# A change to a kernel

A Trainium2 kernel in Tile. Each change is traced through the code before it is run; then its result is given, and at the end why.

## The inputs

From the reference program:

~~~python
D_MODEL = 1024
BATCH = 1
SEQ = 512
DEPTH = 2
MIX_WIDTH = D_MODEL
POOL_WIDTH = MIX_WIDTH // 4
POOL_WINDOWS = (2, 4, 8, 16)
POOL_GROUPS = len(POOL_WINDOWS)
POOL_GROUP_DIM = POOL_WIDTH // POOL_GROUPS
HEAD_DIM = 64
ATTN_WIDTH = MIX_WIDTH - POOL_WIDTH
N_HEADS = ATTN_WIDTH // HEAD_DIM
DILATED_PATTERNS = ((128, 1), (512, 4), (2048, 16))
ROPE_THETA = 500000.0
ROPE_DIM = HEAD_DIM // 4
D_FF = 2816
IN_PROJ_WIDTH = POOL_WIDTH + 3 * ATTN_WIDTH
NORM_EPS = 1e-6
MASK_VALUE = -1e30
DEPTH_2 = 1
D_MIX = D_MODEL
D_A = D_MIX // 2
D_B = D_MIX - D_A
H_A = D_A // HEAD_DIM
H_B = D_B // HEAD_DIM
N_KV = 2
GQA = H_B // N_KV
D_KV = N_KV * HEAD_DIM
CHUNK = 128
CMP_BLOCK = 32
CMP_STRIDE = 16
CMP_HIDDEN = 256
SEL_BLOCK = 64
N_SELECT = 16
WINDOW = 512
Q_BLOCK = 128
N_GATES = 3
D_IN = 2 * D_A + D_B + 6 * D_KV + N_GATES * H_B
D_FF_2 = int(math.ceil(8 * D_MODEL / 3 / 256)) * 256
EPS = 1e-6
NEG = -1e30
FORCE = 1e4
_first_inputs = second_inputs
def setup_inputs(seed=0):
    out = dict(first_inputs(seed))
    for name, value in second_inputs(seed + 1).items():
        if name != "x":
            out[name + "_2"] = value
    return out
def setup_inputs(seed=0):
    import zlib
    import numpy as np
    out = dict(_drawn_inputs(seed))
    spreads = {}
    factors = {}
    for name, (base, spread) in spreads.items():
        noise = np.random.default_rng([zlib.crc32(name.encode()), seed]).standard_normal(out[name].shape)
        drawn = base * np.exp(spread * noise) if base else spread * noise
        out[name] = __import__('jax').numpy.asarray(drawn.astype(out[name].dtype))
    for name, factor in factors.items():
        out[name] = (out[name] * factor).astype(out[name].dtype)
    return out
~~~

## The kernel

This version passes the check below. Parts that the changes do not touch are left out, as marked.

~~~python
# ... lines 1 to 3 stand in the diff
F32 = mybir.dt.float32
F32R = mybir.dt.float32r
I32 = mybir.dt.int32
AF = mybir.ActivationFunctionType
ALU = mybir.AluOpType
AX = mybir.AxisListType
P = 128
S = 512
D = 1024
KC = D // P
# ... lines 14 to 19 stand in the diff
GAINS = (
    ("ffn1_norm", 0), ("ffn1_norm", 1), ("mix_norm", 0), ("mix_norm", 1),
    ("ffn2_norm", 0), ("ffn2_norm", 1), ("final_norm", None), ("norm_mix_w_2", 0),
    ("norm_ffn_w_2", 0), ("final_norm_w_2", None),
)
G_FFN1, G_MIX, G_FFN2, G_FIN, G_MIX2, G_FFN3, G_FIN2, G_AB, G_PROD = 0, 2, 4, 6, 7, 8, 9, 10, 11
# ... lines 26 to 37 left out
def constants():
    c = np.zeros((P, C_N), np.float32)
    p = np.arange(P)
    c[:, C_ID : C_ID + P] = np.eye(P)
    d = np.abs(p[:, None] - (np.arange(896)[None] - 384))
    m = (d <= 64).astype(int) + ((d % 4 == 0) & (d <= 256)) + (d % 16 == 0)
    c[:, C_BIAS : C_BIAS + 896] = np.where(m > 0, -np.log(np.maximum(m, 1)), -NEG)
    c[:, C_CAUS + 384 : C_CAUS + 512] = np.where(p[None] <= p[:, None], 0.0, -NEG)
    t = np.arange(S).reshape(TC, P).T[:, :, None]
    n = np.arange(32)
    c[:, C_CMP : C_CMP + 128] = np.where((16 * n + 31 <= t) & (n < 31), 0.0, -NEG).reshape(P, 128)
    c[:, C_ROWOK : C_ROWOK + 4] = (t[:, :, 0] >= 31)
    c[:, C_TRIL : C_TRIL + P] = p[:, None] <= p[None]
    for ch in range(2):
        for half in range(2):
            w = 2 << (2 * ch + half)
            rows = slice(64 * half, 64 * half + 64)
            pos = np.arange(S)
            cnt = np.minimum(pos + w - 1 - w // 2, S - 1) - np.maximum(pos - w // 2, 0) + 1
            ratio = w / cnt
            c[rows, C_EDGE + 16 * ch : C_EDGE + 16 * ch + 8] = ratio[:8]
            c[rows, C_EDGE + 16 * ch + 8 : C_EDGE + 16 * ch + 16] = ratio[-8:]
            c[rows, C_INVW + ch] = 1.0 / w
    c[:, C_FREQ : C_FREQ + 8] = np.float32(500000.0) ** (-np.arange(0, 16, 2, dtype=np.float32) / np.float32(16))
# ... lines 62 to 75 stand in the diff
            yield _u(w, k0, 4, c0, 256)
# ... lines 77 to 83 stand in the diff
        q, k, v = (w[:, 256 + 768 * j : 1024 + 768 * j] for j in range(3))
        yield from wide_units(q[:, :512])
        yield from wide_units(k[:, :512])
        yield _u(w, 0, 8, 0, P)
        yield _u(w, 0, 8, P, P)
        yield from wide_units(v[:, :512])
        for m in (q, k, v):
            yield _u(m, 0, 4, 512, 256)
            yield _u(m, 4, 4, 512, 256)
        yield from out_units(i["w_out"][l])
        yield from ffn_units(i["ffn2_w_gate"][l], i["ffn2_w_up"][l], i["ffn2_w_down"][l])
    w = i["w_in_2"][0]
    q = _by_kv(w[:, 1024:1536])
    for j in range(4):
        yield _u(q, 0, 8, j * P, P)
    for c0 in (1536, 1664, 1792, 2048):
        yield _u(w, 0, 8, c0, P)
    v = np.concatenate([w[:, 1920:2048], w[:, 2176:2328]], 1)
    for k0, nk in ((0, 3), (3, 3), (6, 2)):
        yield _u(v, k0, nk, 0, 280)
    for n in "kv":
        for k0 in range(0, 16, 4):
            yield _u(i[f"cmp_{n}_w1_2"][0], k0, 4, 0, 256)
    for c0 in (512, 768, 0, 256):
        yield _u(w, 0, 4, c0, 256)
        yield _u(w, 4, 4, c0, 256)
# ... lines 110 to 115 stand in the diff
    arrays = {}
    arrays["xT"] = i["x"][0].T.reshape(KC, P, S).transpose(1, 0, 2)
    arrays["pos"] = i["positions"][0].reshape(TC, P).T
    arrays["consts"] = constants()
    g = [np.asarray(i[n] if l is None else i[n][l]).reshape(KC, P).T for n, l in GAINS]
    a, b = i["out_norm_a_w_2"][0].reshape(4, P).T, _by_kv(i["out_norm_b_w_2"][0][None])[0].reshape(4, P).T
    arrays["gains"] = np.stack(g + [np.concatenate([a, b], 1)], 1)
    z = [i[f"cmp_pos_{n}_2"][0].reshape(16, 2, HD).transpose(1, 2, 0).reshape(P, 16) for n in "kv"]
    arrays["cmp_pos"] = np.stack(z, 1)
    z = [i[f"cmp_{n}_w2_2"][0].reshape(2, P, HD).transpose(1, 0, 2) for n in "kv"]
    arrays["cmp_w2"] = np.stack([np.concatenate([w, w], 2) for w in z], 1)
    arrays["ws"] = i["gmlp_ws_2"][0].transpose(2, 0, 1)
# ... lines 128 to 134 stand in the diff
    arrays["w"] = w
# ... lines 136 to 156 stand in the diff
        x = [keep.tile([P, S], F32, name=f"x{c}") for c in range(KC)]
        consts = keep.tile([P, C_KEEP], F32, name="consts")
        gains = keep.tile([P, NG * KC], F32, name="gains")
        ones = keep.tile([P, 1], F32, name="ones")
        G.memset(ones, 1.0)
        warm = keep.tile([P, 1], F32, name="warm")
        cos = keep.tile([P, TC, 8], F32, name="cos")
        sin = keep.tile([P, TC, 2, 8], F32, name="sin")
        ACT.activation(warm, ones, AF.Silu)
        nc.sync.dma_start(gains[:, : G_PROD * KC], A["gains"].rearrange("p a b -> p (a b)"))
# ... lines 167 to 203 stand in the diff
            PE.matmul(o, w[1], xx[0], start=False, stop=stop)
        def cut(hl, *ix):
            return hl[0][ix], hl[1][ix]
        pair = {}
        sums = {}
        def pair_tile(c):
            return (
                keep.tile([P, S], F32R, name=f"yh{c}", tag=f"yh{c}"),
                keep.tile([P, S], F32R, name=f"yl{c}", tag=f"yl{c}"),
            )
# ... lines 214 to 224 stand in the diff
            split_to(new_pair(c), src, g)
        def split_to(dst, src, g):
            h, l = dst
            ACT.activation(h, src, AF.Copy, scale=g)
            V.scalar_tensor_tensor(l, src, g, h.bitcast(F32), op0=ALU.mult, op1=ALU.subtract)
        def square(src, first, eng=G, on_vector=False):
            if first:
                sums["s"] = small.tile([P, S], F32, name="ss", tag="ss", bufs=1)
                ACT.activation(sums["s"], src, AF.Square)
            else:
                sq = small.tile([P, S], F32, name="sq", tag="sq", bufs=2)
                if on_vector:
                    V.tensor_mul(sq, src, src)
                else:
                    ACT.activation(sq, src, AF.Square)
                eng.tensor_add(sums["s"], sums["s"], sq)
        def rsqrt(r, v):
            n = r.shape[1]
            it = small.tile([P, 8], I32, name="rsi", tag="rsi")
            t = small.tile([P, 8], F32, name="rst", tag="rst")
            it, t = it[:, :n], t[:, :n]
            V.tensor_scalar(it, v.bitcast(I32), 1, None, op0=ALU.logical_shift_right)
            V.tensor_scalar(r.bitcast(I32), it, -1, 0x5F3759DF, op0=ALU.mult, op1=ALU.add)
            for _ in range(3):
                V.tensor_mul(t, r, r)
                V.scalar_tensor_tensor(t, t, -0.5, v, op0=ALU.mult, op1=ALU.mult)
                V.scalar_tensor_tensor(r, t, 1.5, r, op0=ALU.add, op1=ALU.mult)
        def row_factor(s, n, name):
            o = tbank("tst")
            for i in range(TC):
                PE.matmul(o[:, i : i + 1], s[:, i * P : (i + 1) * P], ones, start=True, stop=True)
            v = small.tile([P, TC], F32, name="rv", tag="rv")
            V.tensor_scalar(v, o[:, :TC], 1.0 / n, EPS, op0=ALU.mult, op1=ALU.add)
            r = small.tile([P, TC], F32, name=name, tag="rfac", bufs=6)
            rsqrt(r, v)
            return r
        def spread_out(r):
            o = tbank("tbc")
            for i in range(TC):
                PE.transpose(o[:, i * P : (i + 1) * P], r[:, i : i + 1].to_broadcast([P, P]), ident)
            return o
        def spread(r, b=None):
            o = spread_out(r)
            if b is None:
                b = small.tile([P, S], F32, name="rbc", tag="rbc", bufs=1)
            ACT.copy(b, o)
            return b
        def two_first(n_mid, mid=None, late=None):
            u = [unit(), unit()]
            o = [bank(), bank()]
            def mm(j, k):
                mm3(o[j], cut(u[j], slice(None), slice(k * P, (k + 1) * P)), pair[k], k == 0, k == KC - 1)
            for k in range(KC - 1):
                mm(0, k)
            got = mid() if mid else None
            for k in range(KC - 1):
                mm(1, k)
            got2 = late(got) if late else got
            mm(0, KC - 1)
            mm(1, KC - 1)
            return o, got2
        def one():
            u = unit()
            o = bank()
# ... lines 289 to 328 stand in the diff
            for k0 in range(0, KC, kper):
                u = unit()
                for k in range(k0, min(k0 + kper, KC)):
                    c0 = (k - k0) * ncol
                    for t in range(TC):
                        tok = slice(t * P, (t + 1) * P)
                        mm3(o[t][:, :ncol], cut(pair[k], slice(None), tok),
                            cut(u, slice(None), slice(c0, c0 + ncol)), k == 0, k == KC - 1)
                if k0 == 0 and after_first:
                    got = after_first()
                if between:
                    between()
            return (o, got) if after_first else o
        rope = {}
        def rope_tables():
            with tc.tile_pool(name="rope", bufs=1) as pool:
                pi = pool.tile([P, TC], I32, name="pi")
                nc.sync.dma_start(pi, A["pos"])
                pf = pool.tile([P, TC], F32, name="pf")
                V.tensor_copy(pf, pi)
                ang = pool.tile([P, TC, 8], F32, name="ang")
                V.tensor_tensor(ang, pf.unsqueeze(2).to_broadcast([P, TC, 8]),
                                consts[:, C_FREQ : C_FREQ + 8].unsqueeze(1).to_broadcast([P, TC, 8]), op=ALU.mult)
                n = pool.tile([P, TC, 8], F32, name="n")
                two_pi = 2 * np.pi
                rest, cw = two_pi, []
                for bits in (9, 10, 11):
                    e = 2.0 ** (bits - 1 - np.floor(np.log2(rest)))
                    cw.append(np.floor(rest * e) / e)
                    rest -= cw[-1]
                cw.append(float(np.float32(rest)))
                def reduce(a, unit_, shift):
                    V.tensor_scalar(n, a, float(1 / (two_pi * unit_)), shift, op0=ALU.mult, op1=ALU.add)
                    V.tensor_scalar(n, n, 12582912.0, None, op0=ALU.add)
                    V.tensor_scalar(n, n, -12582912.0, None, op0=ALU.add)
                    for c in cw:
                        V.scalar_tensor_tensor(a, n, float(-c * unit_), a, op0=ALU.mult, op1=ALU.add)
                reduce(ang, 1024.0, 0.0)
                angc = pool.tile([P, TC, 8], F32, name="angc")
                V.tensor_copy(angc, ang)
                reduce(ang, 1.0, 0.0)
                reduce(angc, 1.0, 0.25)
                V.tensor_scalar(angc, angc, float(np.pi / 2), None, op0=ALU.add)
                top = float(np.nextafter(np.float32(np.pi), np.float32(0)))
                for t in (ang, angc):
                    V.tensor_scalar(t, t, top, -top, op0=ALU.min, op1=ALU.max)
                ACT.activation(cos, angc, AF.Sin)
                ACT.activation(sin[:, :, 1, :], ang, AF.Sin)
                V.tensor_scalar(sin[:, :, 0, :], sin[:, :, 1, :], -1.0, None, op0=ALU.mult)
                rope["cos"], rope["sin"] = cos, sin
# ... lines 379 to 385 left out
        def fill_k(k, src, copy=V.tensor_copy):
# ... lines 387 to 417 left out
        def narrow(xn, evac):
            us = [unit(), unit()]
# ... lines 420 to 433 left out
        def mix(l, nxt):
            with tc.tile_pool(name="mix", bufs=2) as pool:
# ... lines 436 to 442 left out
                def stage(w, o, t, r):
# ... lines 444 to 447 left out
                    b = pool.tile([P, 8, 2, 8], F32, name="rb", tag="rb", bufs=1)[:, :n]
                    cs = rope["cos"][:, t, :].unsqueeze(1).to_broadcast([P, n, 8])
                    sn = rope["sin"][:, t]
                    x1, x2 = v[:, :, 0:8], v[:, :, 8:16]
# ... lines 452 to 470 left out
                    pw = small.tile([P, S], F32, name="sq", tag="sq", bufs=2)[:, : 2 * P].rearrange("p (a b) -> p a b", a=2)
# ... lines 472 to 483 left out
                def pool_sums(vp, ch):
                    acc, got = vp, []
                    lo, hi = 0, 544
                    for w in (1, 2, 4, 8)[: 4 if ch else 2]:
                        b = work("win")
                        before, after = (1, 0) if w == 1 else (w // 2, w // 2)
# ... lines 490 to 521 left out
                    def f():
                        for _ in range(next(n)):
                            turn(st, [(nm, next(left))])
# ... lines 525 to 527 left out
                rb = spread(r)
# ... lines 529 to 536 left out
                def beside():
                    def staged(rr, st):
                        def evac(t, o):
                            w = pool.tile([P, 256], F32, name="st4", tag="st4", bufs=4)
                            st.append(stage(w, o, t, rr))
                        return evac
# ... lines 543 to 545 left out
                    for nm, rr in (("q", rq), ("k", r), ("v", None)):
                        st = []
                        for n, piece in enumerate(narrow(xn, staged(rr, st) if rr is not None else evac_v)):
                            if n == TURN and last:
                                turn(*last)
                            yield
                        last = st, [(nm, 4), (nm, 5)]
                    for ch in range(2):
                        h, lo = new_pair(ch)
                        ACT.activation(h, yp[ch], AF.Copy)
                        V.tensor_sub(lo, yp[ch], h.bitcast(F32))
                    pair[2], pair[3] = early[0], early[1]
                    yield from out_part(0, first)
                def first(d, o):
                    V.tensor_add(x[d], o, x[d])
                def second(d, o):
# ... lines 562 to 568 stand in the diff
                prob, pt, outp, den = {}, {}, {}, {}
                def qk_step(t):
                    h, i = divmod(t, TC)
                    pr, half = divmod(h, 2)
                    o = bank()
                    scores(o, qk["q", pr], qk["k", pr], half, slice(i * P, (i + 1) * P), slice(None))
                    return o
                def exp_step(t, o):
# ... lines 577 to 579 left out
                    V.tensor_tensor_reduce(p[:, :S], o, bias[:, b0 : b0 + S], 1.0, 3e38, ALU.add, ALU.min, st[:, 0:1])
                    ACT.activation(p[:, :S], p[:, :S], AF.Exp, bias=st[:, 0:1], scale=-1.0, accum_out=st[:, 2:3])
                    prob[t] = (p, st)
                def norm_step(t):
                    p, st = prob[t]
                    V.reciprocal(st[:, 3:4], st[:, 2:3])
                    G.tensor_scalar(p[:, :S], p[:, :S], st[:, 3:4], 1.0, op0=ALU.mult, op1=ALU.mult)
                def turn_step(t):
                    h, j = divmod(t, TC)
                    o = tbank()
                    for i in range(TC):
                        PE.transpose(o[:, i * P : (i + 1) * P], prob[h * TC + i][0][:, j * P : (j + 1) * P], ident)
                    hh = pool.tile([P, S], F32R, name="pth", tag="pth", bufs=2)
                    ACT.activation(hh, o, AF.Copy)
# ... lines 594 to 598 left out
                def pv_step(t):
                    h, j = divmod(t, TC)
                    pr, half = divmod(h, 2)
# ... lines 602 to 607 left out
                    if j == TC - 1:
# ... lines 609 to 611 left out
                        join(y, o, half, small.tile([P, S], F32, name="sq", tag="sq", bufs=2))
                        if half:
                            if pr < 2:
                                early[pr] = [pool.tile([P, S], F32R, name="qk", tag="qk", bufs=28) for _ in range(2)]
                            else:
                                new_pair(2 + pr)
                            hh, ll = early[pr] if pr < 2 else pair[2 + pr]
                            ACT.activation(hh, y, AF.Copy)
                            (V if pr == 5 else G).tensor_sub(ll, y, hh.bitcast(F32))
                NS = NH * TC
                side, early, xn = beside(), {}, dict(pair)
                for t in range(NS + LP):
# ... lines 624 to 632 left out
                        exp_step(t, sc)
                    if 0 <= t - LT < NS:
                        low_step(t - LT, *turned)
                    for _ in range(2 if t < 20 else 1 + (t % 3 == 0)):
# ... lines 637 to 644 stand in the diff
                    return cm.tile([P, S], F32, name=name, tag="work", bufs=8)
                def hilo(name, shape, p=pool):
                    return p.tile(shape, F32R, name=name + "h", bufs=1), p.tile(shape, F32R, name=name + "l", bufs=1)
                def parts_of(name, n, shape):
                    return [pool.tile(shape, F32R, name=f"{name}{j}", bufs=1) for j in range(n)]
# ... lines 650 to 654 left out
                gate = pool.tile([P, P], F32, name="gate", bufs=1)[:, : TC * 24].rearrange("p (a b) -> p a b", a=TC)
# ... lines 656 to 658 left out
                nc.sync.dma_start(gateb, A["gate_b"])
                nc.sync.dma_start(caus, A["consts"][:, C_CAUS : C_CAUS + S])
                nc.sync.dma_start(cmpb, A["consts"][:, C_CMP : C_CMP + P].rearrange("p (a b) -> p a b", a=TC))
                def scaled(o, r, scale=1.0):
                    w = work("fm")
                    V.scalar_tensor_tensor(w, o, scale, r, op0=ALU.mult, op1=ALU.mult)
                    return w
                c0 = float(np.sqrt(2 / np.pi))
                c1 = float(np.sqrt(8 * 0.044715 * c0))
                def gelu(dst, o, r, rc, q):
                    h = pool.tile([P, 256], F32, name="gh", tag="gh", bufs=2)[: o.shape[0]]
                    ACT.activation(h, o, AF.Copy, scale=r)
                    ACT.activation(q, o, AF.Square, scale=rc)
# ... lines 672 to 677 left out
                    r = small.tile([P, TC], F32, name="rf", tag="rfac", bufs=6)
# ... lines 679 to 683 left out
                def both(_):
                    r1 = row_factor(sums["s"], D, "rf")
                    tot = work("s2")
                    for c in range(KC):
                        sq = work("q2") if c else tot
# ... lines 689 to 692 left out
                with tc.tile_pool(name="cm", bufs=1) as cm:
# ... lines 694 to 706 left out
                    rb = spread(rho)
# ... lines 708 to 715 left out
                    for j in range(2):
                        ws = work("ws")
# ... lines 718 to 766 left out
                    def hidden_t(h):
# ... lines 768 to 771 left out
                        src = o[:, 0:128].rearrange("p (c n) -> p c n", c=2)[:, :, 0:62]
# ... lines 773 to 784 left out
                with tc.tile_pool(name="at", bufs=2) as at:
# ... lines 786 to 789 left out
                    def place(t):
                        hk, i = divmod(t, TC)
                        h, kind = divmod(hk, 2)
                        pr, half = divmod(h, 2)
                        return pr, half, KINDS[kind], TC - 1 - i if h else i
                    def qk_step(t):
                        pr, half, kind, i = place(t)
# ... lines 797 to 808 left out
                    def norm_step(t):
                        pr, half, kind, i = place(t)
# ... lines 811 to 830 left out
                    def pv_step(t):
                        pr, half, kind, j = place(t)
# ... lines 833 to 853 left out
                            join(y, o, half, small.tile([P, S], F32, name="sq", tag="sq", bufs=2))
# ... lines 855 to 878 left out
                    def cmp_turn(pr, half):
                        p, _ = cmp_p.pop((pr, half))
# ... lines 881 to 888 left out
                    def compressed():
# ... lines 890 to 895 left out
                        for g, rows in enumerate((TOP, BOT)):
                            src = o[:, 31 * g : 31 * g + 31]
# ... lines 898 to 914 left out
                    def beside():
                        def half_of(name, done=None):
                            h = at.tile([P, TC, 256], F32, name=name, tag="uv", bufs=3)
                            def evac(t, o):
                                q = at.tile([P, 256], F32, name="gq", tag="gq")
                                gelu(h[:, t, :], o[:, :256], rhalf[:, t : t + 1], rcube[:, t : t + 1], q)
                                if done:
                                    done(t, h)
                            yield h
                            yield from narrow(xn, evac)
                        def square_sum(acc):
                            def f(t, h):
                                sq = small.tile([P, S], F32, name="sq", tag="sq")
                                ACT.activation(sq[:, :256], h[:, t, :], AF.Square, accum_out=acc[:, t : t + 1])
# ... lines 929 to 958 left out
                        def gated(j):
                            for h0 in (4 * j, 4 * j + 2):
                                o = bank("sv")
                                for h in (h0, h0 + 1):
                                    oo = o[:, (h - h0) * 256 : (h - h0 + 1) * 256]
                                    mm3(oo, cut(wss, slice(None), h), tuple(w[:, h].rearrange("p c d -> p (c d)") for w in vs), True, True)
                                    oo = oo.rearrange("p (c d) -> p c d", d=HD)
# ... lines 966 to 986 left out
                    def step(t):
# ... lines 988 to 999 left out
                        if t < NS:
                            pr, half = divmod(t // 8, 2)
# ... lines 1002 to 1004 left out
                            if t % 8 == (5 if early_ else 1):
                                cmp_scores(pr, half)
                            if t % 8 == (6 if early_ else 3):
                                cmp_norm(pr, half)
                            if t == 8:
                                cmp_turn(0, 0)
                            if t % 8 == 5 and not early_:
                                cmp_turn(pr, half)
# ... lines 1013 to 1018 left out
                        add_scaled(d, o, fac["a"])
                    def second(d, o):
                        if d == 0:
                            fac["b"] = spread(row_factor(sums["s"], 512, "rf"))
# ... lines 1023 to 1029 stand in the diff
                        step(t)
                        for _ in range(1 + (t % 3 > 0)):
                            next(side, None)
                    state["spare"] = 0
# ... lines 1034 to 1072 stand in the diff
    import concourse.bacc as bacc
    import concourse.tile as tile
    from concourse.bass_utils import run_bass_kernel_spmd
    i = {n: np.asarray(a) for n, a in inputs.items()}
# ... lines 1077 to 1083 stand in the diff
    r = run_bass_kernel_spmd(nc, [{f"in_{n}": a for n, a in arrays.items()}], core_ids=[0])
    y = r.results[0]["out_0"]
    return np.ascontiguousarray(y.transpose(2, 1, 0).reshape(1, S, D))
~~~

## The check

Each version is built for the chip and then run in the instruction-level simulator with its race detector on. The run must end, and the outputs must be finite and agree with the reference within bounds. A version can fail by a data race, a semaphore race, a deadlock, NaN or inf, wrong values, a read of memory that it has not written, or a refusal by the build. The simulator fills memory that was never written with NaN and refuses most reads of bytes that still belong to an earlier tile. Tile gives a tile its slot at its first write; tiles of one tag take their slots in the order in which the code first writes them, while other ready work may be reordered; a deadlock over slots is found when the kernel is built.

## Change 1, to the kernel above

~~~diff
--- before.py
+++ after.py
@@ -1,3 +1,4 @@
+from contextlib import contextmanager
 import numpy as np
 import concourse.bass as bass
 from concourse import mybir
@@ -14,6 +15,7 @@
 FF = 2816
 NF = FF // P
 TC = S // P
+HALF = S // 2
 HD = 64
 EPS = 1e-6
 NEG = -1e30
@@ -62,14 +64,31 @@
     return c
 def _u(w, k0, nk, c0, nc):
     return w[k0 * P : (k0 + nk) * P, c0 : c0 + nc].reshape(nk, P, nc).transpose(1, 0, 2).reshape(P, nk * nc)
-DOWN = ((0, 8), (8, 8), (16, 6))
+PRODUCTS = ("W11", "S1", "S2", "W12", "S3", "S4", "W22")
+BLOCKS = {"W11": ((0, 0),), "S1": ((1, 0), (1, 1)), "W12": ((0, 1),)}
+PHASES = ((0, 1), (2, 3, 4), (5, 6, 7), (8, 9, 10))
+D_ORDER = (0, 4, 1, 5, 2, 6, 3, 7)
+def ffn_plan():
+    for ph, pairs in enumerate(PHASES):
+        todo = [(ph, p, n) for p in pairs for n in PRODUCTS]
+        ds = [(ph - 1, d) for d in D_ORDER] if ph else []
+        for i, t in enumerate(todo):
+            yield t
+            for j, d in enumerate(ds):
+                if (j + 1) * len(todo) // len(ds) == i + 1:
+                    yield d
+    for d in D_ORDER:
+        yield len(PHASES) - 1, d
 def ffn_units(wg, wu, wd):
-    for f in range(NF):
-        yield _u(wg, 0, 8, f * P, P)
-        yield _u(wu, 0, 8, f * P, P)
-    for d in range(KC):
-        for k0, nk in DOWN:
-            yield _u(wd, k0, nk, d * P, P)
+    for t in ffn_plan():
+        if len(t) == 2:
+            pairs = PHASES[t[0]]
+            yield "D", [_u(wd, 2 * pairs[0], 2 * len(pairs), t[1] * P, P)]
+        else:
+            yield t[2], [
+                np.concatenate([_u(w, 4 * j, 4, (2 * t[1] + i) * P, P) for w in (wg, wu)], 1)
+                for i, j in BLOCKS.get(t[2], ())
+            ]
 def out_units(w):
     for k0 in (0, 4):
         for c0 in range(0, D, 256):
@@ -77,7 +96,7 @@
 def wide_units(w):
     for k in range(0, 8, 2):
         yield _u(w, k, 2, 0, 512)
-def units(i):
+def stages(i):
     for l in range(2):
         yield from ffn_units(i["ffn1_w_gate"][l], i["ffn1_w_up"][l], i["ffn1_w_down"][l])
         w = i["w_in"][l]
@@ -110,6 +129,9 @@
     wo = i["w_o_2"][0]
     yield from out_units(np.concatenate([wo[:512], _by_kv(wo[512:].T).T]))
     yield from ffn_units(i["w_gate_2"][0], i["w_up_2"][0], i["w_down_2"][0])
+def units(i):
+    for u in stages(i):
+        yield u if isinstance(u, tuple) else ("u", [u])
 def _by_kv(w):
     return w.reshape(-1, 2, 4, HD).transpose(0, 2, 1, 3).reshape(-1, 512)
 def kernel_arrays(i):
@@ -128,7 +150,7 @@
     arrays["bs"] = i["gmlp_bs_2"][0].T
     arrays["gnorm"] = np.broadcast_to(i["gmlp_norm_w_2"][0], (P, 512))
     arrays["gate_b"] = np.broadcast_to(i["gate_b_2"][0], (P, 24))
-    us = list(units(i))
+    us = [a for _, group in units(i) for a in group]
     w = np.zeros((len(us), P, 1024), np.float32)
     for j, u in enumerate(us):
         w[j, :, : u.shape[1]] = u
@@ -136,21 +158,22 @@
     arrays["pool_w"] = i["pool_w"].reshape(2, 2, P, HD).transpose(2, 0, 1, 3)
     arrays["pool_s"] = i["pool_scale"].reshape(2, 2, P).transpose(2, 0, 1)
     return {n: np.ascontiguousarray(a) for n, a in arrays.items()}
-def tile_blocks(tc, A, out, phases=("all",)):
+def tile_blocks(tc, A, out):
     nc = tc.nc
     V, ACT, G, PE = nc.vector, nc.scalar, nc.gpsimd, nc.tensor
-    def on(ph):
-        return "all" in phases or ph in phases
     with (
         tc.tile_pool(name="keep", bufs=1) as keep,
         tc.tile_pool(name="wraw", bufs=3) as wraw,
         tc.tile_pool(name="wspl", bufs=3) as wspl,
         tc.tile_pool(name="small", bufs=2) as small,
-        tc.tile_pool(name="ps", bufs=6, space=bass.MemoryType.PSUM) as ps,
+        tc.tile_pool(name="ps", bufs=2, space=bass.MemoryType.PSUM) as ps,
         tc.tile_pool(name="pst", bufs=2, space=bass.MemoryType.PSUM) as pst,
     ):
+        def xbank(j, name):
+            return ps.tile([P, S], F32, name=name, tag=f"x{j}")
         def bank(name="mm"):
-            return ps.tile([P, S], F32, name=name, tag="mm")
+            state["bank"] = (state["bank"] + 1) % 3
+            return xbank(state["bank"], name)
         def tbank(name="tp"):
             return pst.tile([P, S], F32, name=name, tag="tp")
         keep.tile([P, 96], F32, name="pad")
@@ -167,37 +190,127 @@
         ident = consts[:, C_ID : C_ID + P]
         def gain(i, c):
             return gains[:, i * KC + c : i * KC + c + 1]
-        NU = A["w"].shape[0]
-        LOAD, SPLIT = 3, 2
-        raws, parts = {}, {}
-        state = {"next": 0, "dma": 0, "split": 0, "spare": 0}
-        width = A["widths"]
-        def load_unit(j):
-            n = width[j]
-            t = wraw.tile([P, 1024], F32, name="wr", tag="wr")
-            nc.sync.dma_start(t[:, :n], A["w"][j, :, :n])
-            raws[j] = t
-        def split_unit(j):
-            n = width[j]
-            r = raws.pop(j)
+        PLAN, SPLIT = A["plan"], 2
+        first_load = [0]
+        for _, ws in PLAN:
+            first_load.append(first_load[-1] + len(ws))
+        widths = [w for _, ws in PLAN for w in ws]
+        owner = [(j, k) for j, (_, ws) in enumerate(PLAN) for k in range(len(ws))]
+        HOMES = {"wr": 3, "wq": 3, "wd": 3}
+        raws, parts, made, open_ = {}, {}, {}, {h: [] for h in HOMES}
+        state = {"next": 0, "dma": 0, "add": 0, "split": 0, "spare": 0, "bank": 0, "pair": 0, "ffn": None}
+        def home(m):
+            j, _ = owner[m]
+            name = PLAN[j][0]
+            if name == "u":
+                return "wr"
+            if name in ("D", "W12"):
+                return "wd"
+            return "wq" if homes_of[j] % 2 else "wr"
+        homes_of, n = {}, 0
+        for j, (name, _) in enumerate(PLAN):
+            if name == "u":
+                n = 0
+            elif name == "W11":
+                n += 1
+            homes_of[j] = n - 1
+        def load_unit():
+            m = state["dma"]
+            h = home(m)
+            if len(open_[h]) >= HOMES[h] or (h != "wr" and state["ffn"] is None):
+                return False
+            n = widths[m]
+            pool = wraw if h == "wr" else state["ffn"]
+            t = pool.tile([P, 1024], F32, name=h, tag=h, bufs=HOMES[h])
+            nc.sync.dma_start(t[:, :n], A["w"][m, :, :n])
+            raws[m] = t
+            open_[h].append(m)
+            state["dma"] += 1
+            return True
+        def done(m):
+            raws.pop(m)
+            open_[home(m)].remove(m)
+        def loads(j):
+            while state["dma"] < first_load[min(j + 1, len(PLAN))]:
+                if not load_unit():
+                    return False
+            return True
+        def source(j):
+            name, ws = PLAN[j]
+            m = first_load[j]
+            if name in ("u", "D"):
+                return raws[m], ws[0], [m]
+            g = group(j)
+            if name == "W11":
+                g["11"] = m
+                return raws[m], 1024, []
+            if name == "S1":
+                g["21"], g["22"] = m, m + 1
+                t = g["s1"] = state["ffn"].tile([P, 1024], F32, name="wt", tag="wt", bufs=2)
+                V.tensor_add(t, raws[m], raws[m + 1])
+                return t, 1024, []
+            if name == "S2":
+                t = g["s2"] = state["ffn"].tile([P, 1024], F32, name="wt", tag="wt", bufs=2)
+                V.tensor_add(t, g["s1"], raws[g["11"]])
+                return t, 1024, []
+            if name == "W12":
+                g["12"] = m
+                return raws[m], 1024, []
+            if name == "S3":
+                t = raws[g["21"]]
+                V.tensor_add(t, t, raws[g["11"]])
+                return t, 1024, [g["11"], g["21"]]
+            if name == "S4":
+                t = raws[g["12"]]
+                V.tensor_add(t, t, g["s2"])
+                return t, 1024, [g["12"]]
+            return raws[g["22"]], 1024, [g["22"]]
+        groups = {}
+        def group(j):
+            while PLAN[j][0] != "W11":
+                j -= 1
+            return groups.setdefault(j, {})
+        def high(j):
+            if PLAN[j][0] not in ("u", "W11") and state["ffn"] is None:
+                return False
+            if not loads(j):
+                return False
+            src, n, free = source(j)
             h = wspl.tile([P, 1024], F32R, name="wh", tag="wh")
+            ACT.activation(h[:, :n], src[:, :n], AF.Copy)
+            made[j] = src, n, free, h
+            return True
+        def low(j):
+            src, n, free, h = made.pop(j)
             l = wspl.tile([P, 1024], F32R, name="wl", tag="wl")
-            ACT.activation(h[:, :n], r[:, :n], AF.Copy)
             eng = G if state["spare"] and j % state["spare"] == 0 else V
-            state["low"] = eng.tensor_sub(l[:, :n], r[:, :n], h[:, :n].bitcast(F32)).ins
+            state["low"] = eng.tensor_sub(l[:, :n], src[:, :n], h[:, :n].bitcast(F32)).ins
+            for m in free:
+                done(m)
             parts[j] = (h, l)
+        def highs(n):
+            while state["add"] < min(n, len(PLAN)) and high(state["add"]):
+                state["add"] += 1
+        def lows(n):
+            while state["split"] < min(n, state["add"]):
+                low(state["split"])
+                state["split"] += 1
+            loads(state["split"] + 1)
         def ahead(n):
-            while state["split"] < min(n, NU):
-                while state["dma"] < min(state["split"] + LOAD, NU):
-                    load_unit(state["dma"])
-                    state["dma"] += 1
-                split_unit(state["split"])
-                state["split"] += 1
-        def unit():
+            while state["split"] < min(n, len(PLAN)):
+                loads(state["split"] + 2)
+                s = state["split"]
+                highs(s + 1)
+                lows(s + 1)
+                if state["split"] == s:
+                    break
+        def take():
             j = state["next"]
             state["next"] += 1
-            ahead(j + 1 + SPLIT)
             return parts.pop(j)
+        def unit():
+            ahead(state["next"] + 1 + SPLIT)
+            return take()
         def mm3(o, w, xx, start, stop):
             PE.matmul(o, w[0], xx[0], start=start, stop=False)
             PE.matmul(o, w[0], xx[1], start=False, stop=False)
@@ -214,11 +327,30 @@
         def new_pair(c):
             pair[c] = pair_tile(c)
             return pair[c]
-        def prep(c, g):
-            split(c, g)
-            square_x(c)
         def square_x(c):
             square(x[c], c == 0, V if c >= KC - 2 else G)
+        def prep_a(c, g):
+            t = small.tile([P, S], F32, name="sq", tag="sq", bufs=2)
+            ACT.activation(t, x[c], AF.Copy, scale=gain(g, c))
+            V.tensor_sub(t[:, HALF:], t[:, :HALF], t[:, HALF:])
+            h, l = new_pair(c)
+            ACT.activation(h, t, AF.Copy)
+            V.tensor_sub(l, t, h.bitcast(F32))
+        def prep_b(c, g):
+            b = state["ffn"].tile([P, 4, HALF], F32, name="b4", tag="cc", bufs=2)
+            r = state["ffn"].tile([P, 4, HALF], F32, name="r3", tag="cc", bufs=2)[:, :3]
+            ACT.activation(b[:, 0:2], x[c + 4], AF.Copy, scale=gain(g, c + 4))
+            ACT.activation(b[:, 2:4], x[c], AF.Copy, scale=gain(g, c))
+            V.tensor_sub(r[:, 1], b[:, 1], b[:, 3])
+            V.scalar_tensor_tensor(r[:, 0], r[:, 1], -1.0, b[:, 2], op0=ALU.mult, op1=ALU.subtract)
+            V.scalar_tensor_tensor(r[:, 2], r[:, 0], -1.0, b[:, 0], op0=ALU.mult, op1=ALU.subtract)
+            h, l = rest[c] = [state["ffn"].tile([P, 3, HALF], F32R, name=f"r{e}{c}", tag=f"r{e}{c}", bufs=1) for e in "hl"]
+            ACT.activation(h, r, AF.Copy)
+            yh, yl = new_pair(c + 4)
+            ACT.activation(yh, b[:, 0:2], AF.Copy)
+            V.tensor_sub(l, r, h.bitcast(F32))
+            V.tensor_sub(yl, b[:, 0:2], yh.bitcast(F32))
+        rest = {}
         def split(c, g):
             split_of(c, x[c], gain(g, c))
         def split_of(c, src, g):
@@ -289,40 +421,119 @@
             for k in range(KC):
                 mm3(o, cut(u, slice(None), slice(k * P, (k + 1) * P)), pair[k], k == 0, k == KC - 1)
             return o
+        def operand(name, c):
+            if name in ("W11", "S1"):
+                t, j = pair[c], name == "S1"
+            elif name in ("W12", "S4"):
+                t, j = pair[c + 4], name == "S4"
+            else:
+                t, j = [p.rearrange("p a b -> p (a b)") for p in rest[c]], ("S2", "S3", "W22").index(name)
+            return cut(t, slice(None), slice(j * HALF, (j + 1) * HALF))
         def ffn(coef, nxt):
-            with tc.tile_pool(name="ffn", bufs=2) as pool:
-                a = []
-                def gate(g, u, rb):
-                    t1 = pool.tile([P, S], F32, name="t1", tag="t1")
-                    V.tensor_mul(t1, g, rb)
-                    ACT.activation(t1, t1, AF.Silu)
-                    t2 = pool.tile([P, S], F32, name="t2", tag="t2")
-                    V.tensor_mul(t2, u, rb)
-                    V.tensor_mul(t2, t2, t1)
-                    h = pool.tile([P, S], F32R, name="ah", tag="ah", bufs=NF)
-                    l = pool.tile([P, S], F32R, name="al", tag="al", bufs=NF)
-                    ACT.activation(h, t2, AF.Copy)
-                    V.tensor_sub(l, t2, h.bitcast(F32))
-                    a.append((h, l))
-                o, rb = two_first(
-                    0,
-                    mid=lambda: row_factor(sums["s"], D, "rf"),
-                    late=lambda r: spread(r),
-                )
-                gate(*o, rb)
-                for f in range(1, NF):
-                    g = one()
-                    u = one()
-                    gate(g, u, rb)
-                for d in range(KC):
-                    o = bank()
-                    for k0, nk in DOWN:
-                        u = unit()
-                        for k in range(nk):
-                            mm3(o, cut(u, slice(None), slice(k * P, (k + 1) * P)), a[k0 + k],
-                                k0 + k == 0, k0 + k == NF - 1)
+            pool = state["ffn"]
+            a, got, cc, snap = {}, {}, {}, {}
+            later = []
+            def snapshot(name, o, scale=1.0):
+                t = snap[name] = pool.tile([P, S], F32, name="snap", tag="snap", bufs=3)
+                ACT.activation(t, o, AF.Copy, scale=scale)
+            def chunk(f):
+                if f not in cc:
+                    cc[f] = pool.tile([P, 2, 2, HALF], F32, name="cc", tag="cc", bufs=2)
+                return cc[f]
+            def flat(t, half):
+                return t[:, half].rearrange("p a b -> p (a b)")
+            def finish(f):
+                t = cc.pop(f)
+                g, u, hl = t[:, :, 0], t[:, :, 1], []
+                rb = got["rb"].rearrange("p (a b) -> p a b", a=2)
+                def one():
+                    V.tensor_tensor(t, t, rb.unsqueeze(2).to_broadcast([P, 2, 2, HALF]), op=ALU.mult)
+                    ACT.activation(g, g, AF.Silu)
+                def two():
+                    V.tensor_mul(g, g, u)
+                    hl[:] = [pool.tile([P, 2, HALF], F32R, name=f"a{e}", tag=f"a{e}", bufs=12) for e in "hl"]
+                    ACT.activation(hl[0], g, AF.Copy)
+                def three():
+                    V.tensor_sub(hl[1], g, hl[0].bitcast(F32))
+                    a[f] = [w.rearrange("p a b -> p (a b)") for w in hl]
+                later.append([three, two, one])
+            def evac_act(t, o):
+                if len(t) == 3:
+                    n = t[2]
+                    if n in ("W11", "S1", "S2"):
+                        snapshot(n, o[n])
+                    elif n == "W22":
+                        ACT.activation(flat(chunk(2 * t[1] + 1), 0), o[n], AF.Copy, scale=-1.0)
+            def evac(t, o):
+                if len(t) == 2:
+                    d = t[1]
                     V.scalar_tensor_tensor(x[d], o, coef, x[d], op0=ALU.mult, op1=ALU.add)
-                    nxt(d)
+                    if t[0] == len(PHASES) - 1:
+                        nxt(d)
+                    return
+                _, p, n = t
+                if n == "W12":
+                    V.tensor_add(flat(chunk(2 * p), 0), o[n], snap["W11"])
+                elif n == "S3":
+                    V.scalar_tensor_tensor(flat(chunk(2 * p + 1), 1), o[n], -1.0, snap["S1"], op0=ALU.mult, op1=ALU.subtract)
+                elif n == "S4":
+                    V.tensor_add(flat(chunk(2 * p), 1), o[n], snap["S2"])
+                    finish(2 * p)
+                elif n == "W22":
+                    finish(2 * p + 1)
+            def rest_of():
+                for steps in list(later):
+                    steps.pop()()
+                    if not steps:
+                        later.remove(steps)
+            def product(o, w, n, start):
+                for j in range(2):
+                    for c in range(4):
+                        m = 512 * j + c * P
+                        wh, wl = cut(w, slice(None), slice(m, m + P))
+                        xh, xl = operand(n, c)
+                        oo = o[:, j * HALF : (j + 1) * HALF]
+                        PE.matmul(oo, wh, xh, start=start and j == 0 and c == 0, stop=False, skip_group_check=True)
+                        PE.matmul(oo, wh, xl, start=False, stop=False, skip_group_check=True)
+                        PE.matmul(oo, wl, xh, start=False, stop=c == 3, skip_group_check=True)
+            before = None
+            highs(state["next"] + 3)
+            lows(state["next"] + 3)
+            o = {}
+            for i, t in enumerate(ffn_plan()):
+                w = take()
+                if len(t) == 2:
+                    ks = [f for p in PHASES[t[0]] for f in (2 * p, 2 * p + 1)]
+                    while any(f not in a for f in ks):
+                        rest_of()
+                    od = tbank("dn")
+                    for k, f in enumerate(ks):
+                        mm3(od, cut(w, slice(None), slice(k * P, (k + 1) * P)), a[f], k == 0, k == len(ks) - 1)
+                    now = t, od
+                else:
+                    n = t[2]
+                    if n == "W11":
+                        o = {}
+                        o["W11"] = o["S2"] = o["S3"] = o["W22"] = xbank(0, "x1")
+                    elif n == "S1":
+                        o["S1"] = o["S4"] = xbank(1, "x3")
+                    elif n == "W12":
+                        o["W12"] = xbank(2, "x2")
+                    product(o[n], w, n, n in ("W11", "S1", "W12"))
+                    now = t, dict(o)
+                if before:
+                    evac_act(*before)
+                highs(state["next"] + SPLIT)
+                if before:
+                    evac(*before)
+                rest_of()
+                lows(state["next"] + SPLIT)
+                before = now
+                if i == 2:
+                    r = row_factor(sums["s"], D, "rf")
+                if i == 3:
+                    got["rb"] = spread(r)
+            evac(*before)
         def wide(ncol, kper, after_first=None, between=None):
             o = [bank() for _ in range(TC)]
             got = None
@@ -562,7 +773,7 @@
                     first(d, o)
                     square_x(d)
                     if d < 4:
-                        split(d, nxt)
+                        prep_a(d, nxt)
                 NH = 12
                 TURN = 2
                 LT, LP = 5, 7
@@ -637,8 +848,6 @@
                         next(side, None)
                 run(side)
                 run(out_part(4, second))
-                for c in range(4, KC):
-                    split(c, nxt)
         def mix2(nxt):
             with tc.tile_pool(name="mix2", bufs=2) as pool:
                 def work(name):
@@ -1023,7 +1232,7 @@
                         add_scaled(d, o, fac["b"])
                         square_x(d)
                         if d < 4:
-                            split(d, nxt)
+                            prep_a(d, nxt)
                     side, early, xn = beside(), {}, dict(pair)
                     state["spare"] = 1
                     for t in range(NS + LP):
@@ -1034,39 +1243,62 @@
                     run(side)
                     pair[4] = early[0]
                     run(out_part(4, second))
-                    for c in range(4, KC):
-                        split(c, nxt)
         V.tensor_mul(gains[:, G_PROD * KC : (G_PROD + 1) * KC], gains[:, G_FIN * KC : (G_FIN + 1) * KC],
                      gains[:, G_MIX2 * KC : (G_MIX2 + 1) * KC])
+        @contextmanager
+        def layers(g=None):
+            with tc.tile_pool(name="ffn", bufs=2) as pool:
+                state["ffn"] = pool
+                if g is not None:
+                    for c in range(4):
+                        prep_b(c, g)
+                yield
+                state["ffn"] = None
+        def next_ffn(g):
+            def f(d):
+                if d < 4:
+                    prep_a(d, g)
+                else:
+                    prep_b(d - 4, g)
+                square_d(d)
+            return f
+        def square_d(d):
+            square(x[d], d == 0, V if d % 4 == 3 else G)
+        def next_mix(g):
+            def f(d):
+                split(d, g)
+                square_d(d)
+            return f
         for c in range(KC):
             if c in (1, 4):
-                load_unit(state["dma"])
-                state["dma"] += 1
+                load_unit()
             nc.sync.dma_start(x[c], A["xT"][:, c, :])
         nc.sync.dma_start(consts, A["consts"][:, :C_KEEP])
+        with layers():
+            for c in range(4):
+                prep_a(c, G_FFN1)
+                if c == 0:
+                    ahead(1)
+            ahead(2)
+            for c in range(4):
+                prep_b(c, G_FFN1)
+            for c in range(KC):
+                square(x[c], c == 0, V if c >= KC - 2 else G, c % 2 == 1)
+            rope_tables()
+            ffn(0.5, next_mix(G_MIX))
+        mix(0, G_FFN2)
+        with layers(G_FFN2):
+            ffn(0.5, next_ffn(G_FFN1 + 1))
+            ffn(0.5, next_mix(G_MIX + 1))
+        mix(1, G_FFN2 + 1)
+        with layers(G_FFN2 + 1):
+            ffn(0.5, next_mix(G_PROD))
+        mix2(G_FFN3)
+        with layers(G_FFN3):
+            ffn(1.0, square_d)
+        rb = spread_out(row_factor(sums["s"], D, "rf"))
         for c in range(KC):
-            split(c, G_FFN1)
-            if c == 0:
-                ahead(1)
-        ahead(2)
-        for c in range(KC):
-            square(x[c], c == 0, V if c >= KC - 2 else G, c % 2 == 1)
-        rope_tables()
-        for l in range(2):
-            if on(f"ffn1_{l}"):
-                ffn(0.5, lambda d: prep(d, G_MIX + l))
-            if on(f"mix_{l}"):
-                mix(l, G_FFN2 + l)
-            if on(f"ffn2_{l}"):
-                ffn(0.5, lambda d: prep(d, G_PROD if l else G_FFN1 + 1))
-        if on("mix2"):
-            mix2(G_FFN3)
-        if on("ffn3"):
-            ffn(1.0, lambda d: square_x(d))
-        if on("fin"):
-            rb = spread_out(row_factor(sums["s"], D, "rf"))
-            for c in range(KC):
-                V.scalar_tensor_tensor(x[c], x[c], gain(G_FIN2, c), rb, op0=ALU.mult, op1=ALU.mult)
+            V.scalar_tensor_tensor(x[c], x[c], gain(G_FIN2, c), rb, op0=ALU.mult, op1=ALU.mult)
         for c in range(KC):
             nc.sync.dma_start(out[:, c, :], x[c])
 def kernel(**inputs):
@@ -1077,7 +1309,7 @@
     arrays = kernel_arrays(i)
     nc = bacc.Bacc("TRN2", target_bir_lowering=False, num_devices=1, dynamic_dma_scratch_size=1024)
     A = {n: nc.dram_tensor(f"in_{n}", a.shape, mybir.dt.from_np(a.dtype), kind="ExternalInput").ap() for n, a in arrays.items()}
-    A["widths"] = [u.shape[1] for u in units(i)]
+    A["plan"] = [(n, [u.shape[1] for u in us]) for n, us in units(i)]
     out = nc.dram_tensor("out_0", (P, KC, S), F32, kind="ExternalOutput").ap()
     with tile.TileContext(nc) as tc:
         tile_blocks(tc, A, out)
~~~

### Trace

1. Hunks in order.
   - `contextmanager` and `HALF` = 256 are added.
   - `ffn_plan`/`ffn_units` reorder the FFN weights into seven products per chunk pair plus down units "D". `units` wraps the rest as "u".
   - Phases and `on` go. PSUM pool `ps` becomes tags x0..x2 with bufs=2, and `bank()` rotates them.
   - The loader gets homes wr, wq and wd (3 slots each), sources in `wt` (2), and `high`/`low` halves.
   - `prep_a`/`prep_b` build operands in `pair`, `rest` and tag `cc`.
   - `ffn` is rewritten with `snap` (3), `cc` (2), `ah`/`al` (12) and `skip_group_check`.
   - The mix tails call `prep_a`. `layers` opens the FFN pool and the driver changes. `A["plan"]` replaces widths.

2. Algebra, inputs. Let B11, B12 be the token halves of x[0..3] and B21, B22 those of x[4..7]. `prep_a` leaves B11 and B11−B12 = −T1. In `prep_b`, r1 = B22−B12 = T3, r0 = −r1−B11 = −T2 and r2 = −r0−B21 = T4. `operand` maps S2, S3, W22 to r0, r1, r2, and S4 to B22.

3. Algebra, outputs. The weight sums are S1 = W21+W22, S2 = S1+W11, S3 = W21+W11, S4 = W12+S2.
   - Bank x1 goes W11·B11, then −S2·T2, then +S3·T3, then +W22·T4. Expanding, the last is −Y21, and the evacuation has `scale=-1.0`.
   - Y22 = −o − snap(S1), with snap(S1) = −S1·T1.
   - Y12 = x3 + snap(S2), and Y11 = x2 + snap(W11).
   All four agree with the direct products. Do the signs hold? Yes, in every quadrant.

4. Accumulation flags. In `product`, start is true only at j=0, c=0 of W11, S1 and W12. The Trainium skill's PSUM page says that such a matmul clears the bits of the whole bank on the quadrants written, and that a later one without the flag overwrites where the bit is clear. So columns 256:512 (j=1) are overwritten first and then added. S2, S3 and W22 find the bits set and add. Engine reads between them leave the bits alone.

5. Snapshots. Trip 1 issues product S1 (x3) and then `evac_act` of W11 reads x1; S2 comes in trip 2. Trip 3 issues W12 (x2) and snapshots S2 from x1 before S3 in trip 4. Trip 2 snapshots S1 before S4 in trip 5. Each read precedes the next write of its bank in the code, so Tile orders them. A "D" between products delays no product's evacuation: `before` is always handled in the next trip.

6. `cc` slots. `chunk(2p)` first appears when W12 is evacuated and `chunk(2p+1)` when S3 is. `finish(2p)` runs in the W22 trip where no "D" follows S4. `rest_of` pops `one`, `two`, `three` over that trip, the next W11 and S1 where no "D" comes between, and sooner otherwise. The odd chunk ends by S2, before the next W12 evacuation. Two slots suffice. `rb` exists from i == 3 and the first `finish` is at i = 6.

7. `ah`/`al`, 12 slots, 22 allocations (4, 6, 6, 6). Allocation 12 reuses 0, whose last D lies in phase 1. Allocations 16..21 reuse 4..9, whose Ds end in phase 2 (j=7: 8·21//8 = 21). At the end, D of phase 2 follows the last W22 and evacuates it. The first D of phase 3 then finds chunks missing and its `while` runs `rest_of` until they exist. No endless loop.

8. Loader. For group 0, m=0 (W11), 1 and 2 (blocks 21, 22) go to wr, and W12 to wd. Group 1 uses wq, so group 2's wr loads follow the frees at S3 and W22. wd holds block 12 plus Ds; 12 is freed at low of S4 and each D at its own low, so 3 slots cover it. The two loads before `layers()` are m=0 and 1, both wr, which is allowed with `state["ffn"]` None.
   During a mix, `ahead` may do W11, then S1 returns False and the loop breaks. `highs(state["next"] + 3)` makes the rest at FFN entry: three h slots for W11, S1, S2, the last "u" parts already taken.

9. In-place weight sums. S3 writes block 21 after S1's sum has read it, and S2's sum has read 11. Low of W11 and S1 precedes. S4 writes block 12 after low(W12), because steady trips do one high, then one low. `wt` has s1 and s2; s2 is read by S4 before the next group's second `wt` tile. These dependencies are on tiles and are tracked.

10. Next-layer preparation. `D_ORDER` updates 0 before 4, so `prep_b(0)` sees final x[0] and x[4]. Products no longer read `pair` or `rest` then. `prep_b`'s two `cc` tiles find both slots free. `square_d(0)` comes first and opens the sum. After a mix, `layers(g)` runs `prep_b` for all four c before the FFN.

11. Space. Bytes per partition: x 16384, pairs 32768, wraw 12288, wspl 24576, ss/sq/rbc 8192; together 94208. The FFN pool holds wq and wd 24576, wt 8192, cc 8192, snap 6144, rest 24576, ah/al 49152; together 120832. The sum is 215040 of 229376, with a 1024-byte DMA scratch. `C_KEEP` is in left-out lines; ident, frequency, edges and small tiles should need a few KiB. PSUM is 3·2 + 2 = 8 banks.

12. Operand shapes. `ACT.activation(b[:, 0:2], x[c + 4], ...)` pairs [P,2,256] with [P,512], and `V.tensor_sub(yl, b[:, 0:2], ...)` mixes them too. Element counts are equal and the runs contiguous. The Trainium skill does not say that ranks must agree; a builder check remains a risk. The rb broadcast multiply has three free dims, which the 3-D patterns take.

13. Bank rotation elsewhere. Six interchangeable slots become three tags of two. `wide` holds four banks, two of them in one tag. A long-held pv bank and another held bank could share a tag, blocking a third. Whether mix code does that sits in left-out lines, so it gives only a possible deadlock.

14. Weighing. No certain fault was found. The riskiest new access is the snapshot of x1 between S2 and S3, closed by `evac_act(*before)` standing before the next product on that bank. Residual risks are a slot deadlock from the rotation, then a build refusal over ranks. The forecast is a pass.

Verdict before the run: it passes the check (chance of passing: 71 in 100).

### Result

The version passed the check. It also gave the right result on a Trainium2 chip.

## Why change 1 passed

A near version read memory that it had not written, or went out of bounds:

~~~text
RuntimeError: Attempt to read data for sbuf tensor al_838 (id: 146) accessed memory that's uninitialized
~~~

From that version to this one:

~~~diff
--- before.py
+++ after.py
@@ -445,5 +445,5 @@
             def finish(f):
                 t = cc.pop(f)
-                g, u = t[:, :, 0], t[:, :, 1]
+                g, u, hl = t[:, :, 0], t[:, :, 1], []
                 rb = got["rb"].rearrange("p (a b) -> p a b", a=2)
                 def one():
@@ -452,10 +452,9 @@
                 def two():
                     V.tensor_mul(g, g, u)
-                    h, l = a[f] = [pool.tile([P, 2, HALF], F32R, name=f"a{e}", tag=f"a{e}", bufs=12) for e in "hl"]
-                    ACT.activation(h, g, AF.Copy)
+                    hl[:] = [pool.tile([P, 2, HALF], F32R, name=f"a{e}", tag=f"a{e}", bufs=12) for e in "hl"]
+                    ACT.activation(hl[0], g, AF.Copy)
                 def three():
-                    h, l = a[f]
-                    V.tensor_sub(l, g, h.bitcast(F32))
-                    a[f] = [w.rearrange("p a b -> p (a b)") for w in (h, l)]
+                    V.tensor_sub(hl[1], g, hl[0].bitcast(F32))
+                    a[f] = [w.rearrange("p a b -> p (a b)") for w in hl]
                 later.append([three, two, one])
             def evac_act(t, o):
@@ -506,5 +505,5 @@
                 if len(t) == 2:
                     ks = [f for p in PHASES[t[0]] for f in (2 * p, 2 * p + 1)]
-                    while t[0] == len(PHASES) - 1 and later:
+                    while any(f not in a for f in ks):
                         rest_of()
                     od = tbank("dn")
~~~

The place that breaks is the first down product after the first phase boundary. `ffn_plan` gives phase 1 21 products and 8 downs, and 1·21//8 = 2, so the first "D" follows W11 and S1.

`evac` handles the previous item, so the last odd chunk enters `finish` in the W11 trip. `rest_of` runs `one` there and `two` in the S1 trip. When "D" comes, `three` has not been traced.

In this version `a[f]` is set only in `three`, after `V.tensor_sub(hl[1], ...)`. `while any(f not in a for f in ks)` therefore sees the chunk missing and runs `rest_of` until the low half is written.

The near version set `a[f]` already in `two`, and looped only when `t[0] == len(PHASES) - 1`. The first "D" of phase 0 found the entry and `mm3` read the low tile before anything wrote it. The message names `al_838`, which fits the `al` tag. It names no reading instruction, but only the down products read the `al` tiles, and this first "D" is the one that the code issues before the low half's write.

The rule comes from the check and the message: memory must be written before it is read. Tile orders accesses as the code issues them and cannot supply a write that is issued later.

The Winograd-style sums also hold: the products in x1 expand to −Y21, and the three other quadrants come out with the snapshots.

The trace in hindsight. Step 7 came closest to the deciding place: "its `while` runs `rest_of` until they exist". It applied that to the first D of phase 3 alone. The same loop is needed at the first D of phase 0, where the last odd chunk has had `one` and `two` but not `three`. At the first D of phases 1 and 2 it is not: the previous phase's last D (8·21//8 = 21) stands between W22 and the next W11, so `one`, `two` and `three` run in the D, W11 and S1 trips. The trace did not say that registering `a[f]` only after the low half is written carries the case. Step 14 ranked the x1 snapshot as riskiest instead.

The recounted algebra, slots and 215040 bytes stand. The result settles the rank doubt of step 12, the slot-deadlock doubt of step 13 and the space left open in step 11. Steps 11 and 13 rested on left-out lines, step 12 on unknown builder behaviour.

To carry over. When a change splits a producer into deferred steps, run the schedule to the first consumer after each phase boundary, and check that the entry the consumer tests is set only after the last write to every tile it reads.
